# A change to a kernel

A Trainium2 kernel in raw Bass. Each change is traced through the code before it is run; then its result is given, and at the end why.

## The inputs

From the reference program:

~~~python
D_MODEL = 1024
BATCH = 1
SEQ = 512
DEPTH = 1
BRANCH_WIDTH = D_MODEL
N_BRANCH = 3
EPS = 1e-6
NEG_INF = -1e30
FORCED = 1e4
LRU_WIDTH = BRANCH_WIDTH
LRU_BLOCKS = 8
LRU_BLOCK = LRU_WIDTH // LRU_BLOCKS
CONV_WIDTH = 4
LRU_C = 8.0
NSA_HEADS = 16
NSA_KV_HEADS = 4
NSA_GROUP = NSA_HEADS // NSA_KV_HEADS
NSA_HEAD_DIM = BRANCH_WIDTH // NSA_HEADS
NSA_WIDTH = NSA_HEADS * NSA_HEAD_DIM
CMP_BLOCK = 32
CMP_STRIDE = 16
CMP_HIDDEN = 256
SLC_BLOCK = 64
SLC_TOP_N = 8
SLC_Q_BLOCK = 64
WINDOW = 256
Q_BLOCK = 128
GLA_HEADS = 4
GLA_KEY_WIDTH = D_MODEL // 2
GLA_VALUE_WIDTH = BRANCH_WIDTH
GLA_DK = GLA_KEY_WIDTH // GLA_HEADS
GLA_DV = GLA_VALUE_WIDTH // GLA_HEADS
GLA_GATE_RANK = 16
GLA_TAU = 16.0
GLA_CHUNK = 32
REL_BUCKETS = 32
REL_MAX_EXACT = 16
REL_MAX_DIST = 128
D_FF = -(-8 * D_MODEL // (3 * 256)) * 256
IN_WIDTH = sum(IN_SIZES)
DEPTH_2 = 2
N_MIXERS = 2
SSD_D_INNER = 2 * D_MODEL
SSD_HEAD_DIM = 64
SSD_N_HEADS = SSD_D_INNER // SSD_HEAD_DIM
SSD_N_GROUPS = 4
def setup_inputs(seed=0):
    out = dict(first_inputs(seed))
    for name, value in second_inputs(seed + 1).items():
        if name != "x":
            out[name + "_2"] = value
    return out
def setup_inputs(seed=0):
    import zlib
    import numpy as np
    out = dict(_drawn_inputs(seed))
    spreads = {}
    factors = {'lru_b_gates': 8.0,
     'ssd_conv_b_2': 8.0,
     'ssd_d_2': 8.0,
     'ssd_norm_w_2': 8.0,
     'moe_b_router_group_2': 8.0,
     'moe_b_router_expert_2': 7.078}
    for name, (base, spread) in spreads.items():
        noise = np.random.default_rng([zlib.crc32(name.encode()), seed]).standard_normal(out[name].shape)
        drawn = base * np.exp(spread * noise) if base else spread * noise
        out[name] = jnp.asarray(drawn.astype(out[name].dtype))
    for name, factor in factors.items():
        out[name] = (out[name] * factor).astype(out[name].dtype)
    return out
~~~

## The kernel

This version passes the check below. Parts that the changes do not touch are left out, as marked.

~~~python
from contextlib import ExitStack, contextmanager
import numpy as np
import concourse.bass as bass
from concourse import mybir
from concourse.bass import ds
F32 = mybir.dt.float32
F32R = mybir.dt.float32r
I32 = mybir.dt.int32
U32 = mybir.dt.uint32
ALU = mybir.AluOpType
ACT = mybir.ActivationFunctionType
AX = mybir.AxisListType.X
P = 128
S = 512
TT = S // P
D = 1024
KD = D // P
EPS = 1e-6
NEG = -1e30
C_LRU_X, C_LRU_G, C_Q, C_KV = 0, 1024, 2048, 3072
C_GATE = C_KV + 1536
C_GLA_Q = C_GATE + 48
C_GLA_K = C_GLA_Q + 512
C_GLA_V = C_GLA_K + 512
# ... lines 25 to 29 left out
CW = 256
class Settle:
    def __init__(self, eng, sem, base=0):
        self.eng, self.sem, self.base, self.n = eng, sem, base, 0
# ... lines 34 to 39 left out
def stage(nc, *names, also=()):
    sems = [nc.alloc_semaphore(f"{n}_{nc.next_id()}") for n in names]
    with nc.Block() as block:
        yield block, sems
    for sem in RESTING:
        nc.release_semaphore(sem)
    sems = [*sems, *also]
    for sem in sems:
        nc.gpsimd.sem_clear(sem)
    RESTING[:] = sems
class Opening:
    def __init__(self, nc, K, loads, words=2 * KD * P, units=1, ahead=True):
        self.loads, self.loaded = loads, [nc.alloc_semaphore(f"opening_{nc.next_id()}") for _ in loads]
        self.nc, self.K, self.words, self.landed, self.ahead = nc, K, words, 16 * units, ahead
    def begin(self, sp, slots=slice(None)):
        for load, loaded in zip(self.loads[slots], self.loaded[slots]):
# ... lines 56 to 59 left out
    def round_scalar(self, act):
        act.wait_ge(self.loaded[0], self.landed)
        self.nc.scalar.activation(self.K.ahead[:, 0:self.words], self.K.raw[:, 0:self.words], ACT.Copy)
    def round_pool(self, pool):
        pool.wait_ge(self.loaded[0], self.landed)
        self.nc.gpsimd.tensor_copy(self.K.ahead[:, 0:self.words], self.K.raw[:, 0:self.words])
def next_opening(nc, K):
    now = K.opening
    loads = next(K.openings, None)
    K.opening = loads and Opening(nc, K, **loads)
# ... lines 70 to 75 stand in the diff
    return dict(loads=[lambda sp, sem, s=s: load(sp, K.raw_gated[:, s], s, sem) for s in range(2)], units=units)
def all_openings(K, A):
    w_in = A.w_in[0].rearrange("(k p) m -> p k m", p=P)
    w_ssd = A.ssd_w_in_2[0].rearrange("(k p) m -> p k m", p=P)
    yield opening_columns(K, w_in, C_LRU_X, C_LRU_G)
# ... lines 81 to 94 stand in the diff
def constants(nc, K):
    K.ident = nc.alloc_sbuf_tensor("ident", [P, P], F32)
    K.vec = nc.alloc_sbuf_tensor("vec", [P, 2, P], F32)
    K.vec_rows = nc.alloc_sbuf_tensor("vec_rows", [P, 2, P], F32)
def vcol(K, name, i=0, n=1):
    half, at = K.col[name]
    return K.vec[:, half, at + i:at + i + n]
def to_channels(nc, K, src, dst, n, scale=None, residues=False, sort=False):
# ... lines 103 to 111 left out
    with stage(nc, "turned", "rounded", "copied") as (block, (turned, rounded, copied)):
# ... lines 113 to 121 left out
        def _(act):
            for k in range(n):
# ... lines 124 to 126 left out
                nc.scalar.activation(by_token(out), by_tile(K.bank[k % 8][:, :]), ACT.Copy, scale=s).then_inc(rounded if pair else copied, 1)
# ... lines 128 to 140 left out
class Pair:
    def __init__(self, mem, nc, name, shape):
        self.hi, self.lo = (aligned(mem, nc, f"{name}_{part}", shape, F32R) for part in ("hi", "lo"))
class Homes:
    def __init__(self, *homes):
        self.homes = homes
    def __getitem__(self, at):
        p, k, cols = at
        return self.homes[k // KD][p, k % KD, cols]
TERMS = (("hi", "hi"), ("hi", "lo"), ("lo", "hi"))
def product(nc, out, a, b, kt, first=0, total=None):
    total = kt if total is None else total
    for k in range(first, first + kt):
# ... lines 154 to 160 stand in the diff
        if late == "lo":
# ... lines 162 to 169 stand in the diff
        sb = lambda part, dims: aligned(mem, nc, f"cut_{nc.next_id()}_{part}", dims, F32R)
        one = [shape[0], *shape[2:]]
        ahead = K.ahead[:, :]
        names = "abc"[:len(shape) - 2]
        if len(names) > 1:
            ahead = ahead.rearrange(f"p ({' '.join(names)}) -> p {' '.join(names)}", **dict(zip(names, shape[2:])))
        second, lo = sb("hi", one), sb("lo", shape)
        self.hi = (ahead, second[tuple(slice(None) for _ in one)])
        self.lo = tuple(lo[:, s] for s in range(shape[1]))
def part_of(pair, part):
    return pair.hi if part == "hi" else pair.lo
def split_weights(nc, dve, raw, hi, lo, rounded, count):
    nc.vector.tensor_copy(hi, raw).then_inc(rounded, 1)
# ... lines 183 to 200 stand in the diff
    on_pool = None
    def loads(self, sp):
        pass
    def scalar_before(self, act, c):
        pass
# ... lines 206 to 211 left out
    def tensor(self, pe, c, evacuated):
        pass
def project(nc, K, kt, jobs, passes=1, lead=(), beside=Beside(), begin=True, round_next=True):
    n = len(jobs)
    tiles = [job.tiles for job in jobs]
    assert n % 2 == 0 and len({job.loads for job in jobs}) == 1 and (not lead or [job.tiles for job in lead] == tiles)
    loads, total = jobs[0].loads, sum(tiles)
    credit = tiles[-1] + 1
    first = 1 if lead else 0
    def sweep(eng, run, peel=False):
        for c, job in enumerate(lead):
            run(c, job, 0)
        if passes == 1:
            for c, job in enumerate(jobs):
                run(c, job, first)
            return
        begun = first
        if begun == 0 and peel:
            for c, job in enumerate(jobs):
                run(c, job, 0)
            begun = 1
# ... lines 233 to 238 stand in the diff
    raw, w_loaded = K.raw_columns, now.loaded
    with ExitStack() as mem:
        cut = Cut(mem, K, nc, [P, 2, kt, CW])
        with stage(nc, "w_rounded", "w_split", "products", "read_out", *beside.names, also=w_loaded) as (
                block, (w_rounded, w_split, products, read_out, *beside.sems)):
            beside.read = lambda eng, c, m: eng.wait_ge(read_out, credit + sum(tiles[:c]) + m + 1)
            @block.sync
            def _(sp):
                def run(c, job, i):
                    sp.wait_ge(w_split, i * n + c + 1)
                    job.load(sp, raw[:, c % 2], i, w_loaded[c % 2])
                beside.loads(sp)
                for c in range(2, n):
                    run(c, (lead or jobs)[c], 0)
                if lead:
                    with sp.Fori(1, 1 + passes) as i:
                        for c, job in enumerate(jobs):
                            run(c, job, i)
# ... lines 257 to 260 left out
                if begin:
                    sp.wait_ge(w_split, n * (first + passes) + 1)
                    then.begin(sp, slice(0, 1))
                    sp.wait_ge(w_split, n * (first + passes) + 2)
                    then.begin(sp, slice(1, None))
            @block.vector
            def _(dve):
                def run(c, job, i):
                    dve.wait_ge(w_loaded[c % 2], i * (n // 2 * 16 * loads) + 16 * loads * (c // 2 + 1))
                    dve.wait_ge(products, settled(c, i))
                    if now.ahead and c == 0 and isinstance(i, int) and i == 0:
                        nc.vector.tensor_tensor(cut.lo[0], raw[:, 0], cut.hi[0].bitcast(F32), ALU.subtract).then_inc(w_split, 1)
                    else:
                        split_weights(nc, dve, raw[:, c % 2], cut.hi[c % 2], cut.lo[c % 2], w_rounded, i * n + c + 1).then_inc(w_split, 1)
                    beside.vector(dve, c)
                dve.sem_inc(w_split, 2)
                if now.ahead:
                    dve.sem_inc(w_rounded, 1)
                sweep(dve, run, peel=now.ahead)
                for c in range(n, n + beside.lag):
                    beside.vector(dve, c)
                if begin and round_next and then.ahead:
                    dve.wait_ge(products, (first + passes - 1) * total + credit + sum(tiles[:n - 1]))
                    then.round_vector(dve)
            @block.tensor
            def _(pe):
                def run(c, job, i):
                    pe.wait_ge(w_rounded, i * n + c + 1)
                    pe.wait_ge(read_out, settled(c, i))
# ... lines 290 to 296 stand in the diff
            @block.scalar
            def _(act):
                def run(c, job, i):
# ... lines 300 to 306 stand in the diff
            if beside.on_pool:
                block.gpsimd(beside.on_pool)
class NoTail:
    names = ("kept",)
    def __init__(self, nc, K, o):
        self.nc, self.K, self.o = nc, K, o
    def loads(self, sp):
        pass
    def tensor(self, pe):
        pass
    def scalar(self, act, done):
        for b in range(8):
            act.wait_ge(done, b + 1)
            self.nc.scalar.activation(self.o[:, b // 2, (b % 2) * 512:(b % 2 + 1) * 512], self.K.bank[b], ACT.Copy).then_inc(self.sems[0], 1)
# ... lines 321 to 323 left out
def project_model(nc, K, w, kt, x, tail, fresh=None, begin=True, row_scale=None, cut_at=None, slots=None):
    SLOTS = 3
    with ExitStack() as mem:
        now, then = next_opening(nc, K)
        raw, w_loaded = K.raw_rows, now.loaded
        if cut_at is None:
            cut = Pair(mem, nc, f"cut_{nc.next_id()}", [P, SLOTS, D])
        else:
            cut = Names()
# ... lines 333 to 336 left out
        with stage(nc, "w_rounded", "w_split", "x_rounded", "x_split", "products", "done", *tail.names, also=w_loaded) as (
                block, (w_rounded, w_split, x_rounded, x_split, products, done, *tail.sems)):
# ... lines 339 to 427 left out
        last = nc.tensor.transpose(K.banks[:, (8 * t + k) * P:(8 * t + k + 1) * P], src[:, k * P:(k + 1) * P], K.ident[:, :])
# ... lines 429 to 439 left out
    def __init__(self, mem, nc, K, g_row, g_next=None, term=None, junk=None):
        sb = lambda n, s: mem.enter_context(nc.sbuf_tensor(f"rn_{n}_{nc.next_id()}", s, F32))
        self.nc, self.K, self.g_row, self.g_next = nc, K, g_row, g_next
        self.g, self.stat = sb("g", [P, D]), sb("stat", [P, 2, 3, TT])
        self.junk = sb("sq", [P, D]) if junk is None else junk
        self.g2 = None if g_next is None else sb("g2", [P, D])
        self.deep = TT if g_next is not None else 2
        self.term = sb("term", [P, self.deep, D]) if term is None else term
# ... lines 448 to 456 left out
        nc, K, stat = self.nc, self.K, self.stat
# ... lines 458 to 483 left out
        nc, K, stat = self.nc, self.K, self.stat
# ... lines 485 to 515 left out
    def tensor(self, pe):
        g_loaded, squared, meaned, rooted, inverted, scaled, added, squared2, meaned2, rooted2, inverted2, normed, turned, rounded, split = self.sems
        for t in range(TT):
            if self.g_next is None:
                pe.wait_ge(added, t + 1)
                turn_tile(self.nc, self.K, self.K.x[:, t, :], t).then_inc(turned, 1)
            else:
                pe.wait_ge(normed, t + 1)
                turn_tile(self.nc, self.K, self.term[:, t, :], t).then_inc(turned, 1)
class Router:
    def __init__(self, nc, K, A, layer):
        self.nc, self.A, self.layer = nc, A, layer
        words = KD * (EG + NE)
        first = K.ahead_at - 3 * 4 * words
        at = lambda n, part, dtype: nc.alloc_sbuf_tensor_at(f"router{layer}_{part}", [P, KD, EG + NE], dtype, offset=first + 4 * n * words)
        self.whole = at(0, "whole", F32)
        self.cut = Names()
        self.cut.hi, self.cut.lo = at(1, "hi", F32R), at(2, "lo", F32R)
        self.loaded, self.rounded, self.is_split = (nc.alloc_semaphore(f"router{layer}_{n}") for n in ("loaded", "rounded", "is_split"))
# ... lines 535 to 539 left out
        nc, cut = self.nc, self.cut
# ... lines 541 to 546 left out
    def __init__(self, mem, nc, K, g_row, b_row, dst, sort=False, router=None):
        self.router, self.on_pool = router, router and router.split
        sb = lambda n, s: mem.enter_context(nc.sbuf_tensor(f"ln_{n}_{nc.next_id()}", s, F32))
        self.nc, self.K, self.g_row, self.b_row, self.dst, self.sort = nc, K, g_row, b_row, dst, sort
        self.g, self.b = sb("g", [P, D]), sb("b", [P, D])
        self.junk = sb("sq", [P, D]) if K.tail_junk is None else K.tail_junk
        self.total, self.mean, self.square, self.var, self.std, self.rstd = (sb(n, [P, TT]) for n in ("total", "mean", "square", "var", "std", "rstd"))
# ... lines 554 to 560 left out
        K = self.K
# ... lines 562 to 566 left out
        nc, K = self.nc, self.K
# ... lines 568 to 600 left out
        nc, K = self.nc, self.K
# ... lines 602 to 620 left out
    def tensor(self, pe):
        normed, turned = self.sems[8:10]
        for t in range(TT if self.dst is not None else 0):
            pe.wait_ge(normed, t + 1)
            turn_tile(self.nc, self.K, self.K.x[:, t, :], t).then_inc(turned, 1)
# ... lines 626 to 636 left out
    def __init__(self, mem, nc, K, A, xa, wg, gi, y):
        sb = lambda n, shape: mem.enter_context(nc.sbuf_tensor(f"lru_{n}", shape, F32))
        self.nc, self.K, self.A, self.xa, self.wg, self.gi, self.y = nc, K, A, xa, wg, gi, y
        self.xc, self.r, self.part, self.sp8 = sb("xc", [P, KD, S]), sb("r", [P, KD, S]), sb("part", [P, 2, S]), sb("sp8", [P, 5, KD])
        self.u = xa[:, :, 0:S]
# ... lines 642 to 645 left out
    def tensor(self, pe, c, evacuated):
        if c not in (1, 2):
            return
        if c == 1:
            pe.wait_ge(self.on("wg_loaded"), 16)
        for j in range((c - 1) * KD, c * KD):
            pe.wait_ge(self.on("convolved"), j % KD + 1)
            if j >= 4:
                pe.wait_ge(self.on("gated"), j - 3)
            self.nc.tensor.matmul(self.K.bank[self.BANKS[j % 4]], self.wg[:, j, :], self.xc[:, j % KD, :],
                                  start=True, stop=True).then_inc(self.on("gate_products"), 1)
# ... lines 657 to 660 left out
        nc, K, sp8, u = self.nc, self.K, self.sp8, self.u
# ... lines 662 to 676 left out
        nc, K, sp8, r = self.nc, self.K, self.sp8, self.r
# ... lines 678 to 704 left out
        nc, K, xa, xc = self.nc, self.K, self.xa, self.xc
# ... lines 706 to 756 left out
HD = 64
def entry(nc, K, A):
    rows = K.vec_rows
# ... lines 760 to 764 left out
    K.col = {}
    for half, group in enumerate(parts):
        at = 0
# ... lines 768 to 770 left out
    K.bias_rows = nc.dram_tensor("bias_rows", (16, GW), F32, kind="Internal").ap()
# ... lines 772 to 869 left out
class CompressionTables(Beside):
    J = 16
    HJ = J // 2
    def __init__(self, nc, K, A, w, spare, offset):
        self.nc, self.K, self.A, self.w = nc, K, A, w
        J, HJ, NC16 = self.J, self.HJ, S // 16
        def at(name, shape, dtype=F32):
# ... lines 877 to 881 left out
        last = at("w1", [P, HJ, 256])
        first = by_unit(K.x[:, :, :].rearrange("p t d -> p (t d)"))
# ... lines 884 to 888 left out
        self.cut = Names()
        self.cut.hi, self.cut.lo = at("cut_hi", [P, KD, LR.stop], F32R), at("cut_lo", [P, KD, LR.stop], F32R)
# ... lines 891 to 905 left out
def compressed_and_gates(nc, K, A, src, kcT, vc, gate, bias, T):
    J, HJ, NC16 = T.J, T.HJ, S // 16
    w1, w2, pos, offsets, withpos, hid, cut = T.w1, T.w2, T.pos, T.offsets, T.withpos, T.hid, T.cut
    with stage(nc, "turned", "vec_step", "moved", "added", "products", "acted", "outputs", "stored", "bias_loaded",
# ... lines 910 to 925 left out
        def _(pe):
# ... lines 927 to 931 left out
            for kind in range(2):
                pe.wait_ge(T.w1_loaded[kind], 48)
                pe.wait_ge(added, 2 * kind + 2)
                for h in range(2):
                    for j in range(J):
                        half = j // HJ
# ... lines 938 to 981 left out
        def _(act):
# ... lines 983 to 993 left out
            for kind in range(2):
                for h in range(2):
                    act.wait_ge(products, 2 * kind + h + 1)
                    nc.scalar.activation(hid[:, kind, h].rearrange("p a g c -> p (a g c)"), K.bank[1 + 2 * kind + h][:, 0:4 * N_CMP],
                                         ACT.Gelu_apprx_tanh).then_inc(acted, 1)
            for a in range(2):
                act.wait_ge(outputs, a + 1)
                nc.scalar.activation(kcT[a * HD:(a + 1) * HD, :, :].rearrange("p g c -> p (g c)"),
                                     K.bank[5 + a][a * HD:(a + 1) * HD, 0:2 * N_CMP], ACT.Copy).then_inc(stored, 1)
            for a in range(2):
                act.wait_ge(outputs, a + 3)
                nc.scalar.activation(vc[:, a, :, :].rearrange("c g d -> c (g d)"), K.bank[(7 + a) % 8][0:N_CMP, 0:2 * HD],
                                     ACT.Copy).then_inc(stored, 1)
def lru_and_nsa(nc, K, A, y_lru, y):
    w = A.w_in[0].rearrange("(k p) m -> p k m", p=P)
    with ExitStack() as mem:
# ... lines 1010 to 1017 left out
        with ExitStack() as inner:
            xa = inner.enter_context(nc.sbuf_tensor("lru_xa", [P, KD, S + RecurrentUnit.PAD], F32))
            lru_inputs(nc, K, xa, y_lru)
            jobs = []
            for c in range(2):
                jobs.append(channels_job(nc, K.hT, KD, columns(w, lambda i, c=c: C_KV + c * CW),
                                         lambda bank, m, i, c=c: nc.scalar.activation(cmpT[:, 2 * c + m, :], bank, ACT.Copy)))
            for c in range(2):
                jobs.append(channels_job(nc, K.hT, KD, columns(w, lambda i, c=c: C_KV + 512 + c * 512),
# ... lines 1027 to 1033 stand in the diff
        nsa_queries(nc, K, w, qT, tables)
        bias = sb("nsa_bias", [P, 2, 8, S + P])
        compressed_and_gates(nc, K, A, cmpT, kcT, vc, gate, bias, tables)
        nsa_attend(nc, K, A, qT, kT, v, gate, kcT, vc, bias, y)
def backwards(ap):
    (step, n), axes = ap.ap[-1], list(ap.ap[:-1])
    return bass.AP(ap.tensor, ap.offset + step * (n - 1), [*axes, [-step, n]])
def load_heads(w, gp, pair):
    def load(sp, raw, i, sem):
        for r in range(2):
            for a in range(2):
                first = gp * 512 + C_Q + a * CW + (2 * pair + r) * HD
                to = (2 * r + a) * HD
                sp.dma_start(raw[:, :, to:to + HD], w[:, :, first:first + HD]).then_inc(sem, 16)
    return load
def nsa_queries(nc, K, w, qT, tables):
    by_tile = lambda x: x.rearrange("p (t n) -> p t n", t=TT)
    project(nc, K, KD, [
        channels_job(nc, K.hT, KD, load_heads(w, gp, pair),
                     lambda bank, m, i, at=gp * 4 + 2 * pair: nc.scalar.activation(backwards(by_tile(qT[:, at + m, :])), by_tile(bank), ACT.Copy,
                                                                                   scale=HD ** -0.5),
                     loads=4)
        for gp in range(2) for pair in range(2)], beside=tables, begin=False)
def nsa_attend(nc, K, A, qT, kT, v, gate, kcT, vc, bias, y):
# ... lines 1058 to 1063 left out
    with ExitStack() as mem:
# ... lines 1065 to 1070 left out
        with stage(nc, "x_back", "seen_set", "scored", "biased", "exped", "inverted", "gated", "shared", "weighted", "turned", "copied0", "copied1",
# ... lines 1072 to 1102 left out
            def _(pe):
                def score(step):
# ... lines 1105 to 1114 left out
                    for bank, lo, hi, keys in parts:
                        for a in range(2):
                            rows = slice(a * HD, (a + 1) * HD)
# ... lines 1118 to 1166 left out
            def _(dve):
# ... lines 1168 to 1184 left out
                def weigh(step):
                    gp, it, i = STEPS[step]
                    at = step % 3
# ... lines 1188 to 1242 left out
GH, GC = 4, 32
DV = 256
NC = S // GC
PER_TILE = P // GC
# ... lines 1247 to 1249 left out
class AcrossChunks(Beside):
    names = ("factored", "weighed")
    def __init__(self, nc, qt, ke, decay, factors, q_from_start, k_to_end, q_last, k_first):
        self.nc, self.qt, self.ke, self.decay, self.factors = nc, qt, ke, decay, factors
        self.q_from_start, self.k_to_end, self.q_last, self.k_first = q_from_start, k_to_end, q_last, k_first
    def vector(self, dve, c):
        nc = self.nc
        factored, weighed = self.sems
        ends = self.decay[:, :, :].rearrange("p h (t c) -> p h t c", c=PER_TILE)
        before, after, whole = self.factors[:, 0], self.factors[:, 1], self.factors[:, 2, :, :, 0]
# ... lines 1260 to 1275 left out
        if c == 1:
            times(by_chunk(self.q_from_start), by_chunk(self.qt[:, :, :]), spread(before)).then_inc(weighed, 1)
        if c == 2:
            times(by_chunk(self.k_to_end), by_chunk(self.ke[:, :, :]), spread(after)).then_inc(weighed, 1)
        if c == 3:
            times(self.q_last, chunk(self.qt, 3), spread_one(2)).then_inc(weighed, 1)
        if c == 4:
            times(self.k_first, chunk(self.ke, 0), spread_one(1)).then_inc(weighed, 1)
def gla(nc, K, A, y):
# ... lines 1285 to 1287 left out
    with ExitStack() as mem:
        sb = lambda n, s: mem.enter_context(nc.sbuf_tensor(f"gla_{n}", s, F32))
        qt, kt = sb("qt", [P, GH, S]), sb("kt", [P, GH, S])
        ke = sb("ke", [P, GH, S])
        decay = sb("decay", [P, GH, NC])
        factors = sb("factors", [P, 3, GH, TT, PER_TILE])
        gla_keys(nc, K, A, w, qt, kt, ke, decay)
        vog = sb("vog", [P, TT, 2 * D])
# ... lines 1296 to 1305 stand in the diff
        state = sb("state", [P, 2, GH, DV])
        ss = sb("ss", [P, 3, TT, GH])
        junk = K.vec_rows[:, :, :].rearrange("p a b -> p (a b)")
        att_bank, key_bank, turn_banks = K.bank[0], K.bank[1], K.banks[:, 6 * S:8 * S]
        of_head = lambda first, h: K.bank[first + h // 2][:, (h % 2) * DV:(h % 2 + 1) * DV]
# ... lines 1311 to 1463 left out
    def __init__(self, mem, nc, K, A, qt, kt, ke, decay):
        sb = lambda n, shape: mem.enter_context(nc.sbuf_tensor(f"glak_{n}", shape, F32))
        self.nc, self.K, self.A, self.qt, self.kt, self.ke, self.decay = nc, K, A, qt, kt, ke, decay
        self.keep = sb("keep", [P, S])
        self.b, self.e, self.la = (sb(n, [P, GH, S]) for n in ("b", "e", "la"))
# ... lines 1469 to 1482 left out
        nc, K, b, e, la = self.nc, self.K, self.b, self.e, self.la
# ... lines 1484 to 1506 left out
        nc, K, b, e, la = self.nc, self.K, self.b, self.e, self.la
# ... lines 1508 to 1536 left out
def gated(nc, K, tiles, load, n_loads, x_gate, x_value, func, combine, n_combine, fresh=None):
    with ExitStack() as mem:
        now, then = next_opening(nc, K)
        raw, w_loaded = K.raw_gated, now.loaded
        cut = Cut(mem, K, nc, [P, 2, 2, KD, P])
# ... lines 1542 to 1623 left out
    def load(sp, weights, m, sem):
        sp.dma_start(weights[:, 0], w_gate[:, :, ds(m * P + (C_MERGE + b * D), P)]).then_inc(sem, 16)
        if b != 1:
            sp.dma_start(weights[:, 1], A.w_branch[0, b].rearrange("(k p) m -> p k m", p=P)[:, :, ds(m * P, P)]).then_inc(sem, 16)
            return
        src = A.w_branch[0, b].rearrange("(gp a r d) m -> gp a d r m", gp=2, a=2, r=4)
        for gp in range(2):
            for a in range(2):
                sp.dma_start(weights[a * HD:(a + 1) * HD, 1, gp * 4:gp * 4 + 4, :], src[gp, a][:, :, ds(m * P, P)]).then_inc(sem, 16)
    return load
def merge(nc, K, A, y, merged):
    with ExitStack() as mem:
        term = mem.enter_context(nc.sbuf_tensor("merge_term", [P, S], F32))
# ... lines 1637 to 1648 left out
    def load(sp, weights, m, sem):
        for side in range(2):
            sp.dma_start(weights[:, side], w[:, :, ds(m * P + side * D_FF, P)]).then_inc(sem, 16)
# ... lines 1652 to 1667 left out
SH = SG * SE
# ... lines 1669 to 1674 left out
        cut = Pair(mem, nc, "dt_cut", [P, KD, SH])
        e, dt, ecs, keep = (K.raw[0:SH, i * S:(i + 1) * S] for i in range(4))
        wdt = K.raw[:, 4 * S:4 * S + KD * SH].rearrange("p (k h) -> p k h", h=SH)
        bank = lambda k: K.bank[2 + k % RING]
# ... lines 1679 to 1752 left out
class Convolution(Beside):
    GROUP, PAD = 3, 3
    names = ("conv_zeroed", "conv_opened", "conv_tapped", "conv_done", "conv_acted")
    def __init__(self, nc, K, xbc, acc):
        self.nc, self.K, self.xbc, self.acc = nc, K, xbc, acc
        self.n_tiles = xbc.shape[1]
# ... lines 1759 to 1782 left out
    def scalar_after(self, act, c):
        zeroed, opened, tapped, conv_done, acted = self.sems
        for q in range(self.GROUP):
            n = c * self.GROUP + q
            act.wait_ge(conv_done, n + 1)
            self.nc.scalar.activation(self.xbc[:, n, self.PAD:], self.acc[:, q, :], ACT.Silu).then_inc(acted, 1)
def ssd(nc, K, A, tail):
    PAD = 3
    w = A.ssd_w_in_2[0].rearrange("(k p) m -> p k m", p=P)
    with ExitStack() as mem:
        sb = lambda n, s: mem.enter_context(nc.sbuf_tensor(f"ssd_{n}", s, F32))
        z = sb("z", [P, TT, SI])
        ends = nc.alloc_sbuf_tensor_at("ssd_ends", [P, 2, KD, S], F32R, offset=nc.sbuf_base)
        xbc = sb("xbc", [P, 24, S + PAD])
        with ExitStack() as inner:
            sb2 = lambda n, s: inner.enter_context(nc.sbuf_tensor(f"ssd_{n}", s, F32))
            rows = sb2("rows", [P, 4, TT, SH])
            K.csT = sb2("csT", [SH, S])
            with ExitStack() as early:
                xT = K.hT
                project(nc, K, KD, [
                    channels_job(nc, xT, KD, columns(w, lambda i, c=c: i * (2 * CW) + (SI + c * CW)),
                                 lambda bank, m, i, c=c: nc.scalar.activation(xbc[:, ds(i * 4 + 2 * c + m, 1), PAD:], bank, ACT.Copy))
# ... lines 1806 to 1815 stand in the diff
            yT.hi, yT.lo = Homes(K.hT.hi, ends[:, 0]), Homes(K.hT.lo, ends[:, 1])
            ssd_scan(nc, K, A, xbc[:, :, PAD:], xtok, z, rows, yT)
        with ExitStack() as late:
            project_model(nc, K, A.ssd_w_out_2[0], SI // P, yT, tail(late), begin=False, row_scale=lambda k: vcol(K, "ssd_norm", k), slots=K.slots)
def ssd_scan(nc, K, A, xbc, xtok, z, rows, yT):
    UNITS = [(t, g) for t in range(TT) for g in range(SG)]
    N = len(UNITS)
    GWID = SE * SP
# ... lines 1824 to 2008 left out
EG, EE, NE = 4, 8, 32
HID = 512
KH = HID // P
ER = 64
# ... lines 2013 to 2019 left out
GATE, UP, DOWN = range(3)
# ... lines 2021 to 2024 left out
class ExpertSlots:
    WORDS = 6 * WN
    def __init__(self, nc, K, A, layer):
        self.base = nc.sbuf_base
        matrix = lambda n: self.base + 4 * n * WN
        self.places = ((matrix(0), matrix(1), matrix(4)), (matrix(2), matrix(3), matrix(5)))
        self.raw = [[nc.alloc_sbuf_tensor_at(f"slot{layer}_{s}_{which}", [P, WN], F32, offset=place) for which, place in enumerate(places)]
                    for s, places in enumerate(self.places)]
        self.raw.append([K.third[:, :WN], K.third[:, WN:], K.raw[:, :]])
        self.raw = [[x[:, :] for x in slot] for slot in self.raw]
        self.loaded = [[nc.alloc_semaphore(f"w_loaded{layer}_{s}_{which}") for which in range(3)] for s in range(3)]
        self.weights = expert_weights(A, layer)
    def load(self, sp, slot, e, matrices):
        for which in matrices:
            sp.dma_start(self.raw[slot][which], self.weights[which][e]).then_inc(self.loaded[slot][which], 16)
# ... lines 2040 to 2042 left out
        at = nc.sbuf_base
# ... lines 2044 to 2049 left out
        x, y, to = sb("x", [ER, 2, D]), sb("y", [P, 2, HID]), sb("to", [P, 2], U32)
        xT = sb("xT", [P, 2, KD * ER])
        K.y_stored = [nc.alloc_semaphore(f"y_stored{layer}_{s}") for s in range(2)]
        K.x_gathered = [nc.alloc_semaphore(f"x_gathered{layer}_{s}") for s in range(2)]
        K.picked = [nc.alloc_semaphore(f"picked{layer}_{n}") for n in range(2 * TT)]
        picked = nc.alloc_sbuf_tensor_at(f"picked{layer}", [P, 2, TT, D], F32, offset=at)
        K.tail_junk = nc.alloc_sbuf_tensor_at(f"tail_junk{layer}", [P, D], F32, offset=at + 4 * 2 * TT * D)
        K.w_loaded = K.slots.loaded
        moe_route(nc, K, A, layer, weight, expert, pairs, idx, place, K.slots.raw, x, y, to, xT)
        moe_experts(nc, K, A, layer, expert, pairs, idx, place, K.slots.raw, x, y, to, xT, weight, picked, tail)
def moe_route(nc, K, A, layer, weight, expert, pairs, idx, place, raw, x, y, to, xT):
    K.x_rows = nc.dram_tensor(f"x_rows{layer}", (S, D), F32, kind="Internal").ap()
    with ExitStack() as mem:
        sb = lambda n, s, dt=F32: mem.enter_context(nc.sbuf_tensor(f"rt{layer}_{n}", s, dt))
        NL = EG + NE
        br, cut = sb("b", [NL, 1]), K.router.cut
        lgT, lg = sb("logitT", [NL, S]), sb("logit", [P, TT, NL])
        before, ones = sb("before", [P, P]), sb("ones", [P, P])
# ... lines 2068 to 2073 left out
        slot = sb("slot", [P, TT, NE])
# ... lines 2075 to 2078 left out
        beyond, half = sb("beyond", [P, 1]), sb("half", [P, 1])
# ... lines 2080 to 2084 left out
        wide = lambda i, n: st[:, i, :].unsqueeze(2).broadcast_to([P, TT, n])
# ... lines 2086 to 2261 left out
    for _ in range(n):
# ... lines 2263 to 2271 left out
        gate, h, hT = sb("gate", [ER, 2, HID]), sb("h", [ER, 2, HID]), sb("hT", [P, 2, KH * ER])
# ... lines 2273 to 2296 left out
                def load(b, e, slot, users, matrices=(GATE, UP, DOWN)):
                    for which in matrices:
                        used = down_ready if which == DOWN else gate_up_ready
                        sp.wait_ge(used, users)
                        sp.dma_start(raw[slot][which], weights_d[which][ds(e, 1)].rearrange("e p f -> p (e f)")).then_inc(w_loaded[slot][which], 16)
# ... lines 2302 to 2458 left out
AH = 8
AR = 4
ROPE = 16
def attention_constants():
    half = ROPE // 2
# ... lines 2464 to 2475 left out
class Rotation(Beside):
# ... lines 2477 to 2479 left out
    def __init__(self, nc, K, A, turn, posi, scratch, cos, sin, masks, qk, swap):
        self.nc, self.K, self.A, self.turn, self.posi, self.scratch = nc, K, A, turn, posi, scratch
        self.cos, self.sin, self.masks, self.qk, self.swap = cos, sin, masks, qk, swap
        self.const_dram = nc.inline_tensor(attention_constants(), name="attention_constants").ap()
# ... lines 2484 to 2488 left out
    def loads(self, sp):
# ... lines 2490 to 2494 left out
    def vector(self, dve, c):
        if c < 2:
            self.angles(dve, c)
        if self.pair(c - 3):
            n, tiles = self.pair(c - 3)
# ... lines 2500 to 2529 left out
    def scalar_after(self, act, c):
# ... lines 2531 to 2534 left out
        if self.pair(c):
            n, tiles = self.pair(c)
            half = ROPE // 2
# ... lines 2538 to 2541 left out
            for base in (0, HD):
                for to, start in ((base, base + half), (base + half, base)):
                    act.dma_start(self.swap[to:to + half, n % 2], tiles[start:start + half]).then_inc(self.swapped(n)[0], 16)
    def on_pool(self, pool):
# ... lines 2546 to 2548 left out
        for c in range(3 * self.PER_PASS):
            if self.pair(c):
                n, tiles = self.pair(c)
                pool.wait_ge(*self.swapped(n))
                nc.gpsimd.tensor_tensor(tiles, tiles, self.cos[:, :].unsqueeze(1).broadcast_to([P, 2, S]), ALU.mult).then_inc(self.on("by_cos"), 1)
                pool.wait_ge(self.on("by_cos"), n + 1)
                pool.wait_ge(self.on("by_sin"), n + 1)
                nc.gpsimd.tensor_tensor(tiles, tiles, self.swap[:, n % 2], ALU.add).then_inc(self.on("rotated"), 1)
def attention(nc, K, A, tail):
    w = A.attn_w_qkv_2[0].rearrange("(k p) m -> p k m", p=P)
    HW = AH * HD
    MASKS = AR * S + 2 * P
    with ExitStack() as mem:
        sb2 = lambda n, s: mem.enter_context(nc.sbuf_tensor(f"dil_{n}", s, F32))
        qk_at = nc.sbuf_base
        qk = sb2("qk", [P, 3, 8, S])
        v = sb2("v", [P, 3, TT, HW])
        const = sb2("const", [P, MASKS + 3 * S])
        masks, scratch = const[:, 0:MASKS], const[:, MASKS:]
        with ExitStack() as early:
            sb3 = lambda n, s, dt=F32: early.enter_context(nc.sbuf_tensor(f"dil_{n}", s, dt))
            xT = K.hT
# ... lines 2571 to 2585 stand in the diff
        project_model(nc, K, A.attn_w_o_2[0], HW // P, oT, tail(mem), cut_at=K.slots.places[1][GATE], slots=K.slots)
def attend_residues(nc, K, masks, qk, v, oT):
    STEPS = [(it, r) for it in range(AH // 2) for r in range(AR)]
    N = len(STEPS)
    W = S + 2 * P
# ... lines 2591 to 2594 left out
    with ExitStack() as mem:
# ... lines 2596 to 2598 left out
        with stage(nc, "scored", "near_peak", "biased", "exped", "shared", "weighted", "turned", "copied0", "copied1", "valued", "rounded", "kept") as (
# ... lines 2600 to 2602 left out
            def _(pe):
                def score(step):
# ... lines 2605 to 2608 left out
                    for bank, lo, g, keys in ((0, 0, 0, slice(0, S)), (1, 0, 1, toks), (1, P, 2, toks)):
                        for a in range(2):
                            rows = slice(a * HD, (a + 1) * HD)
# ... lines 2612 to 2718 left out
        K.router, K.tail_junk, K.slots = Router(nc, K, A, layer), None, ExpertSlots(nc, K, A, layer)
        mixer(nc, K, A, norm(layer, 0, K.hT))
        moe(nc, K, A, layer, norm(layer, 1, None if layer else K.hT, sort=True))
def program(nc, A, out):
    RESTING.clear()
    K = Names()
    K.out = out[0]
    K.banks = nc.alloc_psum_tensor("bank", [P, 8 * S], F32)
    K.bank = [K.banks[:, i * S:(i + 1) * S] for i in range(8)]
    K.wide_bank = K.banks[:, 4 * S:6 * S]
    K.x = nc.alloc_sbuf_tensor("x_tok", [P, TT, D], F32)
    constants(nc, K)
    K.y_rows = nc.dram_tensor("y_rows", (2 * 2 * S, HID), F32, kind="Internal").ap()
    raw = nc.alloc_sbuf_tensor("raw", [P, 2 * KD * CW], F32)
    K.raw = raw
    K.raw_columns = raw[:, :].rearrange("p (s k c) -> p s k c", s=2, k=KD)
# ... lines 2735 to 2785 left out
~~~

## The check

Each version is built for the chip and then run in the instruction-level simulator with its race detector on. The run must end, and the outputs must be finite and agree with the reference within bounds. A version can fail by a data race, a semaphore race, a deadlock, NaN or inf, wrong values, a read of memory that it has not written, or a refusal by the build. The simulator fills memory that was never written with NaN and refuses most reads of bytes that still belong to an earlier tile. The race detector takes semaphore waits and drains, with what follows from them, as order. Queue order serves between TensorE's matmuls and transposes, except in the row-tile case below; on another engine it does not order a compute instruction's write after an earlier compute instruction's read, whatever the distance. It also counts as data races, when nothing orders them, two engines on one PSUM bank and 32-partition quadrant, reads included; two matmuls from different row tiles of one tiling mode into one bank and quadrant; and two Pool instructions in which different Q7 cores both read or both write the same 16 partitions, the cores being counted from each operand's start partition. A wait on an engine's compute instruction covers its earlier compute instructions. Most reads of SBUF or PSUM bytes last written under another tensor's name are refused, padding included.

## Change 1, to the kernel above

~~~diff
--- before.py
+++ after.py
@@ -70,6 +70,8 @@
     return now, K.opening
 def opening_columns(K, w, *columns):
     return dict(loads=[lambda sp, sem, s=s, at=at: sp.dma_start(K.raw_columns[:, s], w[:, :, at:at + CW]).then_inc(sem, 16) for s, at in enumerate(columns)])
+def opening_wide(K, w, at):
+    return dict(loads=[lambda sp, sem, s=s: load_wide(sp, w, K.raw_columns[:, s], s * (KD // 2), at, sem) for s in range(2)])
 def opening_rows(K, w):
     return dict(loads=[lambda sp, sem, s=s: sp.dma_start(K.raw_rows[:, s, :], w[s * P:(s + 1) * P, :]).then_inc(sem, 16) for s in range(3)], words=D)
 def opening_gated(K, load, units=2):
@@ -81,14 +83,14 @@
     yield opening_columns(K, w_in, C_KV, C_KV + CW)
     yield dict(loads=[lambda sp, sem, s=s: load_heads(w_in, 0, s)(sp, K.raw_columns[:, s], 0, sem) for s in range(2)], units=4)
     yield dict(opening_columns(K, w_in, C_GLA_Q, C_GLA_Q + CW), ahead=False)
-    yield opening_columns(K, w_in, C_GLA_V, C_GLA_V + CW)
+    yield opening_wide(K, w_in, C_GLA_V)
     for b in range(3):
         yield opening_gated(K, load_branch(A, b), 5 if b == 1 else 2)
     yield opening_rows(K, A.w_out[0])
     yield opening_gated(K, load_ffn(A))
     yield opening_rows(K, A.w_ffn_out[0])
     yield opening_columns(K, w_ssd, SI, SI + CW)
-    yield opening_columns(K, w_ssd, 0, CW)
+    yield opening_wide(K, w_ssd, 0)
     yield dict(opening_rows(K, A.ssd_w_out_2[0]), ahead=False)
     yield opening_columns(K, A.attn_w_qkv_2[0].rearrange("(k p) m -> p k m", p=P), 0, CW)
     yield dict(opening_rows(K, A.attn_w_o_2[0]), ahead=False)
@@ -154,7 +156,7 @@
         for n, (pa, pb) in enumerate(TERMS):
             last = nc.tensor.matmul(out, a(pa, k), b(pb, k), start=(k == 0 and n == 0), stop=(k == total - 1 and n == len(TERMS) - 1))
     return last
-def product_high_first(nc, out, a, b, kt, weights_first, low_ready):
+def product_high_first(nc, out, a, b, kt, weights_first, low_ready, begins=True, ends=True):
     split = (lambda pa, pb: pa) if weights_first else (lambda pa, pb: pb)
     for late in ("hi", "lo"):
         terms = [(pa, pb) for pa, pb in TERMS if split(pa, pb) == late]
@@ -162,8 +164,8 @@
             low_ready()
         for k in range(kt):
             for n, (pa, pb) in enumerate(terms):
-                last = nc.tensor.matmul(out, a(pa, k), b(pb, k), start=(late == "hi" and k == 0 and n == 0),
-                                        stop=(late == "lo" and k == kt - 1 and n == len(terms) - 1))
+                last = nc.tensor.matmul(out, a(pa, k), b(pb, k), start=(begins and late == "hi" and k == 0 and n == 0),
+                                        stop=(ends and late == "lo" and k == kt - 1 and n == len(terms) - 1))
     return last
 class Cut:
     def __init__(self, mem, K, nc, shape):
@@ -183,18 +185,31 @@
     dve.wait_ge(rounded, count)
     return nc.vector.tensor_tensor(lo, raw, hi.bitcast(F32), ALU.subtract)
 class Job:
-    def __init__(self, tiles, load, multiply, evacuate, loads=1):
-        self.tiles, self.load, self.multiply, self.evacuate, self.loads = tiles, load, multiply, evacuate, loads
+    def __init__(self, tiles, load, multiply, evacuate, loads=1, bank=None):
+        self.tiles, self.load, self.multiply, self.evacuate, self.loads, self.bank = tiles, load, multiply, evacuate, loads, bank
 def columns(w, column):
     return lambda sp, raw, i, sem: sp.dma_start(raw, w[:, :, ds(column(i), CW)]).then_inc(sem, 16)
-def channels_job(nc, x, kt, load, evacuate, loads=1):
+def channels_job(nc, x, kt, load, evacuate, loads=1, bank=None):
     def multiply(bank, weights, m, low_ready):
         return product_high_first(nc, bank[:, :], lambda part, k: weights(part)[:, k, m * P:(m + 1) * P], lambda part, k: part_of(x, part)[:, k, :], kt, True, low_ready)
-    return Job(CW // P, load, multiply, lambda bank, m, i: evacuate(bank[:, :], m, i), loads)
-def tokens_job(nc, x, kt, load, evacuate, rows=lambda t: slice(t * P, (t + 1) * P)):
+    return Job(CW // P, load, multiply, lambda bank, m, i: evacuate(bank[:, :], m, i), loads, bank)
+def tokens_jobs(nc, w, x, kt, at, evacuate, bank=None):
+    half = kt // 2
+    wide = lambda slot: slot.rearrange("p (k b) c -> p k (b c)", b=2)
+    def multiply(second):
+        first = half if second else 0
+        def run(bank, weights, t, low_ready):
+            return product_high_first(nc, bank, lambda part, k: part_of(x, part)[:, first + k, t * P:(t + 1) * P],
+                                      lambda part, k: wide(weights(part))[:, k, :], half, False, low_ready, begins=not second, ends=second)
+        return run
+    load = lambda first: lambda sp, raw, i, sem: load_wide(sp, w, raw, first, at, sem)
+    return [Job(TT, load(0), multiply(False), None, bank=bank), Job(TT, load(half), multiply(True), lambda bank, t, i: evacuate(bank, t), bank=bank)]
+def load_wide(sp, w, raw, first, at, sem):
+    sp.dma_start(raw.rearrange("p (k b) c -> p k (b c)", b=2), w[:, first:first + KD // 2, at:at + 2 * CW]).then_inc(sem, 16)
+def tokens_job(nc, x, kt, load, evacuate, rows=lambda t: slice(t * P, (t + 1) * P), bank=None):
     def multiply(bank, weights, t, low_ready):
         return product_high_first(nc, bank[:, 0:CW], lambda part, k: part_of(x, part)[:, k, rows(t)], lambda part, k: weights(part)[:, k, :], kt, False, low_ready)
-    return Job(TT, load, multiply, lambda bank, t, i: evacuate(bank[:, 0:CW], t, i))
+    return Job(TT, load, multiply, lambda bank, t, i: evacuate(bank[:, 0:CW], t, i), bank=bank)
 class Beside:
     names = ()
     lag = 0
@@ -233,6 +248,10 @@
         with eng.Fori(begun, first + passes) as i:
             for c, job in enumerate(jobs):
                 run(c, job, i)
+    def bank_of(c, m):
+        if jobs[c].bank is not None:
+            return K.bank[jobs[c].bank + m]
+        return K.bank[(c if jobs[c].tiles < TT else c // 2) % 2 * TT + m]
     def settled(c, i):
         return i * total + (credit + sum(tiles[:c]) - tiles[c - 1])
     now, then = next_opening(nc, K)
@@ -290,7 +309,7 @@
                     for m in range(job.tiles):
                         beside.tensor_before(pe, c, m)
                         low_ready = lambda: pe.wait_ge(w_split, i * n + c + 3) if m == 0 else None
-                        job.multiply(K.bank[c % 2 * TT + m], lambda part: part_of(cut, part)[c % 2], m, low_ready).then_inc(products, 1)
+                        job.multiply(bank_of(c, m), lambda part: part_of(cut, part)[c % 2], m, low_ready).then_inc(products, 1)
                     beside.tensor(pe, c, lambda c, m: pe.wait_ge(read_out, credit + sum(tiles[:c]) + m + 1))
                 pe.sem_inc(products, credit)
                 sweep(pe, run)
@@ -300,7 +319,10 @@
                     beside.scalar_before(act, c)
                     for m in range(job.tiles):
                         act.wait_ge(products, i * total + (credit + sum(tiles[:c]) + m + 1))
-                        job.evacuate(K.bank[c % 2 * TT + m], m, i).then_inc(read_out, 1)
+                        if job.evacuate is None:
+                            act.sem_inc(read_out, 1)
+                        else:
+                            job.evacuate(bank_of(c, m), m, i).then_inc(read_out, 1)
                     beside.scalar_after(act, c)
                 act.sem_inc(read_out, credit)
                 sweep(act, run)
@@ -1027,7 +1049,7 @@
                                          lambda bank, m, i, c=c: nc.scalar.activation(kT[:, 2 * c + m, :], bank, ACT.Copy)))
             for c in range(2):
                 jobs.append(tokens_job(nc, K.hT, KD, columns(w, lambda i, c=c: C_KV + 768 + c * 512),
-                                       lambda bank, t, i, c=c: nc.scalar.activation(v[:, t, c * CW:(c + 1) * CW], bank, ACT.Copy)))
+                                       lambda bank, t, i, c=c: nc.scalar.activation(v[:, t, c * CW:(c + 1) * CW], bank, ACT.Copy), bank=c * TT))
             project(nc, K, KD, jobs, beside=RecurrentUnit(inner, nc, K, A, xa, wg, gi, y_lru))
         qT = sb("nsa_q", [P, 8, S])
         tables = CompressionTables(nc, K, A, w, wg, nc.sbuf_base + 4 * 2 * 8 * (S + P))
@@ -1296,10 +1318,11 @@
         across = nc.alloc_sbuf_tensor_at("gla_across", [P, 2, GH, TT, GC], F32, offset=K.lr_at)
         q_last, k_first = across[:, 0], across[:, 1]
         q_from_start, k_to_end = y[:, 0:GH, :], y[:, GH:2 * GH, :]
-        project(nc, K, KD, [
-            tokens_job(nc, K.hT, KD, columns(w, lambda i, c=c: C_GLA_V + c * CW),
-                       lambda bank, t, i, c=c: nc.scalar.activation(vog[:, t, c * CW:(c + 1) * CW], bank, ACT.Copy if c < 4 else ACT.Silu))
-            for c in range(8)], beside=AcrossChunks(nc, qt, ke, decay, factors, q_from_start, k_to_end, q_last, k_first), round_next=False)
+        jobs = []
+        for c in range(4):
+            jobs += tokens_jobs(nc, w, K.hT, KD, C_GLA_V + 2 * c * CW, lambda bank, t, c=c: nc.scalar.activation(
+                vog[:, t, 2 * c * CW:2 * (c + 1) * CW], bank, ACT.Copy if c < 2 else ACT.Silu))
+        project(nc, K, KD, jobs, beside=AcrossChunks(nc, qt, ke, decay, factors, q_from_start, k_to_end, q_last, k_first), round_next=False)
         mask, eps = sb("mask", [P, P]), sb("eps", [P, 1])
         attm = sb("attm", [P, 2, GH, P])
         keT = sb("keT", [P, 2, GH, P])
@@ -1806,10 +1829,11 @@
                     for c in range(2)], passes=6)
                 with nc.sbuf_tensor("conv_acc", [P, Convolution.GROUP, S], F32) as acc:
                     conv = Convolution(nc, K, xbc, acc)
-                    project(nc, K, KD, [
-                        tokens_job(nc, xT, KD, columns(w, lambda i, c=c: c * CW),
-                                   lambda bank, t, i, c=c: nc.scalar.activation(z[:, t, c * CW:(c + 1) * CW], bank, ACT.Silu))
-                        for c in range(8)], beside=conv, begin=False)
+                    jobs = []
+                    for c in range(4):
+                        jobs += tokens_jobs(nc, w, xT, KD, 2 * c * CW, lambda bank, t, c=c: nc.scalar.activation(
+                            z[:, t, 2 * c * CW:2 * (c + 1) * CW], bank, ACT.Silu))
+                    project(nc, K, KD, jobs, beside=conv, begin=False)
             xtok = sb2("xtok", [P, TT, SI + SG * SN])
             steps_and_tokens(nc, K, A, w, rows, lambda k: xbc[:, k, PAD:], xtok)
             yT = Names()
@@ -2571,15 +2595,12 @@
             cos, sin, turn, posi, swap = sb3("cos", [P, S]), sb3("sin", [P, S]), sb3("turn", [P, 2]), sb3("posi", [P, S], I32), sb3("swap", [P, 2, 2, S])
             jobs = []
             for i in range(3):
-                for part in range(3):
-                    for c in range(2):
-                        load = lambda sp, raw, _, sem, at=i * 3 * HW + part * HW + c * CW: sp.dma_start(raw, w[:, :, at:at + CW]).then_inc(sem, 16)
-                        if part < 2:
-                            jobs.append(channels_job(nc, xT, KD, load, lambda bank, m, _, i=i, part=part, c=c: nc.scalar.activation(
-                                qk[:, i, 4 * part + 2 * c + m, :], bank, ACT.Copy, scale=1.0 if part else HD ** -0.5)))
-                        else:
-                            jobs.append(tokens_job(nc, xT, KD, load, lambda bank, t, _, i=i, c=c: nc.scalar.activation(
-                                v[:, i, t, c * CW:(c + 1) * CW], bank, ACT.Copy)))
+                for n, (part, c) in enumerate((part, c) for part in range(2) for c in range(2)):
+                    load = lambda sp, raw, _, sem, at=i * 3 * HW + part * HW + c * CW: sp.dma_start(raw, w[:, :, at:at + CW]).then_inc(sem, 16)
+                    jobs.append(channels_job(nc, xT, KD, load, lambda bank, m, _, i=i, part=part, c=c: nc.scalar.activation(
+                        qk[:, i, 4 * part + 2 * c + m, :], bank, ACT.Copy, scale=1.0 if part else HD ** -0.5), bank=(2 * n + (0 if i % 2 else TT)) % 8))
+                jobs += tokens_jobs(nc, w, xT, KD, i * 3 * HW + 2 * HW, lambda bank, t, i=i: nc.scalar.activation(v[:, i, t, :], bank, ACT.Copy),
+                                    bank=0 if i % 2 else TT)
             project(nc, K, KD, jobs, beside=Rotation(nc, K, A, turn, posi, scratch, cos, sin, masks, qk, swap))
         oT = Pair(mem, nc, "dil_oT", [P, HW // P, S])
         attend_residues(nc, K, masks, qk, v, oT)
~~~

### Trace

1. The hunks in order.
- `opening_wide`: two opening loads into `K.raw_columns[:, s]` through `load_wide`.
- `all_openings`: the GLA value and SSD `z` projections use it.
- `product_high_first`: `begins` and `ends` gate `start` and `stop`.
- `Job.bank`, `tokens_jobs`, `load_wide`: a pair of jobs, each half of K and 512 columns wide, the first with `evacuate` None.
- `bank_of(c, m)` replaces `K.bank[c % 2 * TT + m]` on PE and ACT.
- ACT: `act.sem_inc(read_out, 1)` for a job without evacuation.
- `lru_and_nsa`: `bank=c * TT` on the two token jobs.
- `gla`, `ssd`: eight token jobs become four pairs writing `vog`, `z`.
- `attention`: explicit banks for channel jobs, one pair for `v`.

2. Layout. A slot is `[P, 8, 256]`; `"p (k b) c -> p k (b c)"` with b=2 gives `[P, 4, 512]`, contiguous, 2048 words, equal to `words = 2 * KD * P`. The source `w[:, first:first + 4, at:at + 512]` matches. One DMA adds 16, as `loads=1` and `units=1` count. Opening slot 0 loads k 0..3 and slot 1 k 4..7 at `C_GLA_V` (or 0), which is what jobs 0 and 1 multiply with `first` 0 and 4. `multiply` applies the same `wide` view to the cut, and the split is elementwise. The output is `[128, 512]` fp32, one bank, the limit in the Trainium skill's "PSUM — Partial Sum Buffer". No buffer grows.

3. Accumulation. Does another `start` land in a bank between the two halves? In `gla` and `ssd` all tiles are 4, so `bank_of` gives `c // 2 % 2 * 4 + m`: jobs 0,1 use banks 0-3, jobs 2,3 banks 4-7, jobs 4,5 banks 0-3, jobs 6,7 banks 4-7. Job 0 starts bank m at its first matmul; job 1 has `begins=False` and adds. Only these two jobs write those banks in between. `vog` gets columns 0:512 up to 1536:2048, Copy for c<2, the same split at 1024 as the old `c < 4`.

4. Bank reuse in `gla`/`ssd`. credit = 5, `settled(c, 0)` = 5 + 4c − 4 = 4c+1. `read_out` is 5 plus ACT's increments, so job c needs 4c−4 of them: jobs 0..c−2 whole. Job 4 needs 12: jobs 0-2, so the reads of banks 0-3 in job 1 are counted. Job 6 needs 20, covering job 3. Job 1 needs none and follows job 0 on PE, where the skill's "PSUM — Partial Sum Buffer" says matmuls start and complete in program order. Job 2 writes banks 4-7 while ACT reads 0-3: disjoint.

5. The bare increment. Can `act.sem_inc` overtake an evacuation still in flight? The same page warns that a sequencer-side increment fires once earlier instructions are dispatched, not completed. Job 1's activations carry increments 5..8; job 2's bare ones are 9..12. Job 2's first is held by `act.wait_ge(products, 5 + 8 + 1)`, tile 0 of job 2. PE starts job 2 at `read_out` ≥ 9, four increments, all from job 0's bare ones. So job 2's tile 0 is not ordered after job 1's last activation.

6. Following it. Job 1's last activation (bank 3) issues at `products` ≥ 13; the bare increment issues at ≥ 14. No wait on `read_out` and no drain stands between them on ACT. Each activation completes in turn; at least the last can be outstanding when the bare increment fires. PE's wait for job 3 is `read_out` ≥ 13, eight increments. It can be met by job 1's four activations, or by three of them plus job 2's first bare increment. The order of two increments straddling the value 13 is fixed by no wait. The data survive: job 3 writes banks 4-7, not bank 3. Job 4 waits for 17, which needs all twelve, unless job 3's activations contribute; those complete after job 1's, ScalarE's queue being strict FIFO, and they follow job 2's bare increments in issue. The fault is therefore in the semaphore only: a wait that different increments can meet.

7. Is the passing code's `act.sem_inc(read_out, credit)` the same case? It is the first increment, before any activation carrying `read_out`, so nothing is in flight on that semaphore. The reverse boundary, bare increments of job 0 followed by job 1's activations, is ordered, since the bare ones execute before the later dispatch. Only activation-then-bare is new; it occurs at jobs 1→2, 3→4, 5→6, met by the waits at 13, 21, 29. In `gla`, `AcrossChunks` prints no ScalarE hook, so nothing printed intervenes. The SP and DVE waits use `w_split` and `products`, unchanged in count.

8. `lru_and_nsa`, which runs earlier. Tiles are [2,2,2,2,4,4]. `bank_of` gives `c % 2 * 4 + m` for jobs 0-3; jobs 4, 5 get banks 0+m and 4+m, equal to the old `c % 2 * TT`. Every job evacuates. Projections of channel jobs without `bank` keep their old banks as well, because their tiles are 2 < TT. `bank_of` indexes `jobs[c]` also for lead jobs, whose tiles are asserted equal.

9. `attention`. Six jobs per i, tiles [2,2,2,2,4,4], credit 5. i=0: channel banks 4,6,0,2 (pairs), tokens 4-7. i=1: 0,2,4,6, tokens 0-3. i=2 as i=0. Job 4 writes 4-7, last read in jobs 0,1; it waits for jobs ≤2. Job 6 writes 0,1, read in job 2. Job 7 writes 2,3. Job 8 writes 4,5, read in job 5; it waits for jobs ≤6. Job 10 writes 0-3, read in jobs 6,7; it waits for ≤8. Job 14 writes 0,1, read in job 11, covered by ≤12. The opening loads columns 0 and CW, still jobs 0 and 1. `v[:, i, t, :]` is 512 wide. The bare increment recurs: job 3's activations precede job 4's, and job 5 waits for `read_out` ≥ 5+12−4 = 13, the count ending at job 3's last activation. Whether `Rotation` uses a bank or waits in between is in lines left out.

10. `ssd` repeats step 4; `scalar_after` puts Silu activations on ACT between jobs and waits on `conv_done`, not on `read_out`; whether ACT waits for those activations before the bare increments is in the lines of `scalar_before` left out.

11. Weighing. Shapes, columns, flags and bank rotation close. The one open finding is the bare `act.sem_inc(read_out, 1)` behind an unfinished activation that increments the same semaphore, first met in `gla` at PE's wait `read_out` ≥ 13 for job 3. It is structural, independent of schedule, and harms no bank at that point, so a semaphore race ranks above a data race. The version is expected to fail there.

Verdict before the run: it fails with a semaphore race (chance of passing: 22 in 100).

### Result

The version failed with a semaphore race.

~~~text
SemaphoreRace: PE (I-4992) waits for semaphore $218 read_out_4751 >= 13, which can be met by Activation (I-5257) (incremented it to 10), Activation (I-5259) (incremented it to 11), Activation (I-5261) (incremented it to 12), Activation (I-5263) (incremented it to 13) and also by Activation (I-5257) (incremented it to 10), Activation (I-5259) (incremented it to 11), Activation (I-5265) (incremented it to 14), Activation (I-5267) (incremented it to 15): on hardware the wait may pass after either.
~~~

## Trying a fix

Steps 5 and 6 found it. PE's I-4992 is job 3's wait for 13. I-5257 to I-5263, 10 to 13, are job 1's activations; I-5265 and I-5267 are job 2's bare `act.sem_inc`. Step 6 foresaw one overtaken activation, the message two. ACT must first wait for 13.

~~~diff
--- before.py
+++ after.py
@@ -321,4 +321,6 @@
                         act.wait_ge(products, i * total + (credit + sum(tiles[:c]) + m + 1))
                         if job.evacuate is None:
+                            if m == 0:
+                                act.wait_ge(read_out, i * total + (credit + sum(tiles[:c])))
                             act.sem_inc(read_out, 1)
                         else:
~~~

ACT waits for 13, 21 and 29 before the bare runs, so each comes after the activations PE's wait counted. The same line covers `ssd` and `attention`. The awaited increments are earlier ones of ACT itself, the opening credit included, so no cycle of waits arises. No count or space changes. The remaining risk is a second fault hidden behind this one, in the left-out parts of `Rotation` or `Convolution`, or a refused wait of ACT on its own semaphore. Chance of passing: 85 in 100.

The patched version passed the check.

The pass confirms that one wait of ACT ahead of the bare run removes the reported race, with the paired halves, `begins`, `ends` and the banks kept; the patched version was not run on a chip. It cures the fault for the check and gives up ACT raising the bare increments while its last evacuations are in flight. The forecast's "13, 21 and 29" fit `gla` and `ssd`; in `attention` the same line waits for 13, 29 and 45, and a first job without evacuation waits for the credit, 5.

## Why change 1 failed

The Trainium skill's "PSUM — Partial Sum Buffer" gives the rule: a sequencer-side increment fires once earlier instructions are dispatched, not completed. An increment that a wait did not count is safe when it is ordered after that wait, or after the increments that were counted. Before the change every increment behind the opening `act.sem_inc(read_out, credit)` was carried by an activation, and that opening one preceded them all.

On a chip. Only the checker objects to this; by the code and the pages no harm to the result on a chip follows (not run).

The trace in hindsight. Steps 5 and 6 decided it: a bare increment behind unfinished activations, with PE's wait at 13. Recounted, credit 5, 4c+1, the waits 13, 21, 29 and the bank lists of steps 3 and 9 hold. The message does not name the stage; `ssd` has the same wait at 13 for its job 3, and `attention` has one for its job 5; `gla` is likely, because it comes first in program order. Step 7 rested on `AcrossChunks` lines partly left out, step 9 on `Rotation`'s. The message reports one wait, so it does not show whether the race is in `ssd` or `attention` too. The patched version keeps the bare increments in all three, each run of them behind ACT's own wait, and passes.

To carry over. When a change makes an engine raise a semaphore with a bare `sem_inc`, check whether earlier instructions of that engine carry `then_inc` on the same semaphore and can still be in flight. Then test each waited value for a second set of increments that reaches it.
